# A change to a kernel

A Trainium2 kernel in Tile. Each change is traced through the code before it is run; then its result is given, and at the end why.

## The inputs

From the reference program:

~~~python
D_MODEL = 1024
BATCH = 1
SEQ = 1024
DEPTH = 2
N_MIXERS = 2
CONV_EXPAND = 2
CONV_WIDTH = D_MODEL * CONV_EXPAND
CONV_K = 3
HEAD_DIM = 64
HEADS_PER_GROUP = D_MODEL // HEAD_DIM
DILATED_GROUPS = ((128, 1), (512, 4), (2048, 16))
N_GROUPS = len(DILATED_GROUPS)
ATTN_WIDTH = HEADS_PER_GROUP * HEAD_DIM
QKV_COLS = N_GROUPS * 3 * ATTN_WIDTH
BLOCK = 128
N_BUCKETS = 32
MAX_DISTANCE = 2048
EPS = 1e-6
N_CONV_LAYERS = (DEPTH + 1) // 2
N_ATTN_LAYERS = DEPTH // 2
kernel_name = "hybrid_shortconv_dilated_attn_trunk"
_drawn_inputs = setup_inputs
def setup_inputs(seed: int = 0) -> dict:
    key = jax.random.key(seed)
    ks = jax.random.split(key, 12)
    f32 = jnp.float32
    nc, na = N_CONV_LAYERS, N_ATTN_LAYERS
    x = jax.random.normal(ks[0], (BATCH, SEQ, D_MODEL), f32)
    conv_norm = 1.0 + 0.1 * jax.random.normal(ks[1], (nc, D_MODEL), f32)
    conv_w_in = jax.random.normal(ks[2], (nc, D_MODEL, 4 * CONV_WIDTH), f32) * D_MODEL ** -0.5
    conv_w = jax.random.normal(ks[3], (nc, CONV_K, CONV_WIDTH), f32) * CONV_K ** -0.5
    conv_w_out = jax.random.normal(ks[4], (nc, CONV_WIDTH, D_MODEL), f32) * CONV_WIDTH ** -0.5
    attn_norm = 1.0 + 0.1 * jax.random.normal(ks[5], (na, D_MODEL), f32)
    attn_w_in = jax.random.normal(ks[6], (na, D_MODEL, QKV_COLS + ATTN_WIDTH), f32) * D_MODEL ** -0.5
    attn_q_gain = 1.0 + 0.1 * jax.random.normal(ks[7], (na, N_GROUPS, HEAD_DIM), f32)
    attn_k_gain = 1.0 + 0.1 * jax.random.normal(ks[8], (na, N_GROUPS, HEAD_DIM), f32)
    attn_w_out = jax.random.normal(ks[9], (na, ATTN_WIDTH, D_MODEL), f32) * ATTN_WIDTH ** -0.5
    rel_bias = 0.5 * jax.random.normal(ks[10], (N_BUCKETS, N_GROUPS * HEADS_PER_GROUP), f32)
    return {"x": x, "conv_norm": conv_norm, "conv_w_in": conv_w_in, "conv_w": conv_w,
            "conv_w_out": conv_w_out, "attn_norm": attn_norm, "attn_w_in": attn_w_in,
            "attn_q_gain": attn_q_gain, "attn_k_gain": attn_k_gain, "attn_w_out": attn_w_out,
            "rel_bias": rel_bias}
def setup_inputs(seed=0):
    import zlib
    import numpy as np
    out = dict(_drawn_inputs(seed))
    spreads = {}
    factors = {'attn_norm': 4.017, 'attn_q_gain': 8.0, 'attn_k_gain': 8.0}
    for name, (base, spread) in spreads.items():
        noise = np.random.default_rng([zlib.crc32(name.encode()), seed]).standard_normal(out[name].shape)
        drawn = base * np.exp(spread * noise) if base else spread * noise
        out[name] = __import__('jax').numpy.asarray(drawn.astype(out[name].dtype))
    for name, factor in factors.items():
        out[name] = (out[name] * factor).astype(out[name].dtype)
    return out
~~~

## The kernel

This version passes the check below. Parts that the changes do not touch are left out, as marked.

~~~python
import math
from contextlib import ExitStack, nullcontext
import numpy as np
import concourse.bass as bass
import concourse.tile as tile
from concourse import mybir
from concourse._compat import with_exitstack
F32 = mybir.dt.float32
F32R = mybir.dt.float32r
I32 = mybir.dt.int32
AF = mybir.ActivationFunctionType
OP = mybir.AluOpType
AX = mybir.AxisListType
PSUM = bass.MemoryType.PSUM
DRAM = bass.MemoryType.DRAM
P = 128
D = 1024
S = 1024
KT = D // P
HALF = 512
PAD = 64
E = 2048
NE = E // P
H = 16
HP = H // 2
G = 3
# ... lines 27 to 29 left out
def trunk(ctx: ExitStack, tc: tile.TileContext, a, out):
    nc = tc.nc
    consts = ctx.enter_context(tc.tile_pool(name="consts", bufs=1))
    dram = ctx.enter_context(tc.tile_pool(name="dram", bufs=1, space=DRAM))
# ... lines 34 to 44 left out
        raw = wp.tile([P, 1024], F32, name="wraw", tag="wraw", bufs=2)
        nc.sync.dma_start(raw, src)
        return raw
    def rsqrt(pool, src, n, name, y=None):
# ... lines 49 to 52 left out
        for _ in range(3):
# ... lines 54 to 60 left out
    cw = const("conv_w", [P, NE, 3])
    g2 = const("attn_norm", [P, KT])
# ... lines 63 to 65 left out
    ng2 = consts.tile([P, KT], F32, name="ng2")
# ... lines 67 to 74 left out
    sqacc = consts.tile([P, S], F32, name="sqacc")
# ... lines 76 to 79 left out
        ps = pool.tile([P, HALF], F32, name="st", tag="st")
# ... lines 81 to 84 left out
        cs = slice(hf * HALF, hf * HALF + HALF)
        pb = pool.tile([P, HALF], F32, name="st", tag="st")
# ... lines 87 to 97 left out
    x1d = dram.tile([KT, P, S], F32, name="x1d")
    vecd = dram.tile([G, H, 512], F32, name="vecd")
# ... lines 100 to 104 left out
    zd = dram.tile([HP, P, S], F32, name="zd")
    nld = dram.tile([HP, 2, S * 4], F32, name="nld")
    fd = dram.tile([HP, G, 2, S], F32, name="fd")
    ydc = dram.tile([2, NE, P, HALF], F32, name="ydc")
    ymd = dram.tile([5, 4, P, HALF], F32, name="ymd")
    def half(hf):
        return slice(hf * HALF, hf * HALF + HALF)
# ... lines 112 to 119 stand in the diff
            pool = sle if slot in "ef" else sl
            return pool.tile([P, 4, 2, HALF], F32R, name="blk" + slot, tag="blk" + slot)
        def ftile():
            t = fp.tile([P, HALF], F32, name="f", tag="f", bufs=12)
            return t
        def gtile():
            t = cp.tile([P, HALF], F32, name="g", tag="g", bufs=3)
            return t
        def raw_w(src, parts=1):
            t = wq.tile([P, 1024], F32, name="wr", tag="wr", bufs=2)
            for c in range(parts):
# ... lines 131 to 140 stand in the diff
            for kt in range(KT):
                xt = X[hf, kt] = ftile()
                if kt % 4 == 0:
                    B[kt // 4, hf] = block("abfg"[2 * hf + kt // 4])
                nc.sync.dma_start(xt, a["x"][hf, kt])
                if hf == 0 and kt < 4:
# ... lines 147 to 149 left out
                    cs = slice(c * HALF, c * HALF + HALF)
                    nc.sync.dma_start(raws[k][:, cs], a["conv_w_in"][0, k][:, cs])
                hi, lo = (B[kt // 4, hf][:, kt % 4, i] for i in range(2))
# ... lines 153 to 159 left out
        def square(hf, kt):
            cs = slice(hf * HALF, hf * HALF + HALF)
            xt = X[hf, kt]
            if kt == 0:
                nc.scalar.activation(sqacc[:, cs], xt, AF.Square)
            else:
                nc.scalar.activation(xt, xt, AF.Square)
                nc.vector.tensor_tensor(sqacc[:, cs], sqacc[:, cs], xt, op=OP.add)
        def mixed(T):
            def x_tile(hf, kt):
                t = ftile()
                nc.sync.dma_start(t, a["x"][hf, kt])
                return t
            def put(n, i, t):
                if i == 0:
                    T[n] = block(" dcef"[n])
                nc.scalar.activation(T[n][:, i, 0], t, AF.Copy)
                nc.vector.tensor_tensor(T[n][:, i, 1], t, T[n][:, i, 0].bitcast(F32), op=OP.subtract)
# ... lines 178 to 196 left out
            ps = cst.tile([P, HALF], F32, name="st", tag="st")
# ... lines 198 to 201 left out
        def row_spread(hf):
            cs = slice(hf * HALF, hf * HALF + HALF)
            rt = rts[hf]
            pb = cst.tile([P, HALF], F32, name="st", tag="st")
# ... lines 206 to 209 left out
        def tables(v):
# ... lines 211 to 215 left out
            def use():
                pv = cst.tile([P, HALF], F32, name="st", tag="st")
                nc.tensor.matmul(pv[:H], rel[:, v * H:(v + 1) * H], oh, start=True, stop=True)
                vs = ftile()[:H]
                nc.scalar.activation(vs, pv[:H], AF.Copy)
                nc.gpsimd.dma_start(vecd[v], vs)
# ... lines 222 to 244 stand in the diff
            yield w
            s1 = mix(r2[:, lo_], r2[:, up_], OP.add)
            s2 = mix(s1, r1[:, lo_], OP.subtract)
            w[6] = split_w(s2)
            yield w
            w[5] = split_w(s1)
            yield w
            s3 = mix(r1[:, lo_], r2[:, lo_], OP.subtract)
            w[7] = split_w(s3)
            yield w
            w[4] = split_w(r2[:, up_])
            yield w
            s4 = mix(r1[:, up_], s2, OP.subtract)
            w[3] = split_w(s4)
            yield w
        def product(ps, w, b, new, end, apart=True):
# ... lines 261 to 268 left out
        def copied(ps):
            t = ftile()
            nc.scalar.activation(t, ps, AF.Copy)
            return t
# ... lines 273 to 306 stand in the diff
            def vb_of(e):
                if e not in VB:
                    VB[e] = cp.tile([P, 2 + S], F32, name="vb", tag="vb")
# ... lines 310 to 330 stand in the diff
                for kt in range(KT):
                    w, b = W[k][kt // 4], B[kt // 4, hf]
                    ws = slice(kt % 4 * P, kt % 4 * P + P)
# ... lines 334 to 338 left out
                t = [cps.tile([P, HALF], F32, name="pp", tag="pp") for _ in range(2)]
# ... lines 340 to 347 left out
            def evac(e, k, hf, ps):
                cs = half(hf)
# ... lines 350 to 400 left out
            pairs = [(e, pr) for e in range(1, NE) for pr in range(2)][1:]
            NI = len(pairs)
            YB, YT = {}, {}
            slots = [(n, at) for n in range(NI - 2, NI + 4) for at in range(10 if n == NI else 7)]
            jobs = {}
            def plan(k, d, key, slot, i, src):
                t, k = {}, slots.index((NI - 1, 0)) + k
                def load():
                    t["f"] = ftile()
                    nc.sync.dma_start(t["f"], src)
                def split():
# ... lines 412 to 418 stand in the diff
                else:
                    rest2.append(split)
            rest2 = []
            for ks, d, key, slot in (((1, 2, 3, 4), YB, (0, 0), "a"), ((5, 5, 6, 7), YB, (1, 0), "b"),
# ... lines 423 to 427 left out
                for i, k in enumerate(ks):
                    plan(k, d, key, slot, i, ymd[key, i] if d is YT else
                         ydc[key[1], 4 * key[0] + i] if d is YB else ydc[key[0], 8 + 4 * key[1] + i])
            ym = {}
            def y_load(i, n):
                for key, hf, e in (((0, 0, i), (1, 1, i)), ((2, 1, i + 4),), (), ((3, 0, i + 4),))[n]:
                    ym[key] = ftile()
                    nc.sync.dma_start(ym[key], ydc[hf, e])
# ... lines 436 to 442 stand in the diff
                dts = (n - NI, n - NI + 4)
                v = {}
                def x_tile(c, hf):
                    t = v["t", c, hf] = ftile()
                    nc.sync.dma_start(t, a["x"][hf, dts[c]])
# ... lines 448 to 495 stand in the diff
                    return out_pair(n, w)
                e, pr = pairs[n]
                v = {}
# ... lines 499 to 542 stand in the diff
                for f in jobs.pop((n, at), ()):
                    f()
                if n >= NI:
                    return
                e, pr = pairs[n]
                for f, m in ((y_load, n - 9), (y_mix, n - 10)):
                    if at == 2 and 0 <= m < 16:
                        f(m // 4, m % 4)
                if at or pr:
                    return
                if 3 <= e < 6:
                    use.pop(e - 3)()
                if 2 <= e < 5:
# ... lines 556 to 662 stand in the diff
                pairs += [("qk",) + units[2 * m], ("qk",) + units[2 * m + 1]]
                pairs += [("z", 2 * (m // 3 - 1))] if m in (3, 6) else []
                pairs += [("v", 2 * m)]
            pairs += [("z", 4), ("z", 6)]
            def sources(p):
                if p[0] == "qk":
                    return [a["wqk"][p[1], p[2], i] for i in range(2)]
# ... lines 670 to 675 stand in the diff
                    space["t"] = block("c").rearrange("p a b c -> p (a b c)").bitcast(F32)
                return space["t"]
            def out_tile(which):
                return spare()[:, 2 * S + which * S:3 * S + which * S]
            due = {}
            def pair(n, w):
                p = pairs[n]
                kind = p[0]
                v, u = {}, {}
                def got(col, hf, t, ps=None):
                    cs = half(hf)
                    if kind == "qk":
                        if ps is not None:
                            t = copied(ps)
# ... lines 690 to 700 stand in the diff
                        g = units[p[1] + col][1]
                        if g == 0:
                            vt = vt.rearrange("p (x n b q) -> p n b x q", x=4, n=2, b=4)[:, hf]
                            t, r = (y.rearrange("p (b x q) -> p b x q", b=4, x=4) for y in (t, r))
                        elif g == 1:
# ... lines 706 to 722 left out
                def norm():
                    pst = cst.tile([P, HALF], F32, name="st", tag="st")
                    nc.tensor.matmul(pst[:, :64], swap, u["st"].rearrange("p w c -> p (w c)"), start=True, stop=True)
# ... lines 726 to 737 left out
                    for hf in range(2):
                        for which in range(2):
# ... lines 740 to 747 left out
                            else:
# ... lines 749 to 751 left out
                                raw, rb = (y.rearrange("p (s c) -> p s c", c=c) for y in (raw, rb))
# ... lines 753 to 766 left out
                if kind == "qk":
                    due[n + 2, 0] = [norm]
                elif kind == "v":
                    for i in range(4):
                        due[n + 2, i + 1] = [lambda i=i: turn(i // 2, i % 2)]
# ... lines 772 to 801 stand in the diff
                if (n, at) == (0, 4):
                    stats(cst, sm)
                elif n == 1 and 2 <= at < 6:
# ... lines 805 to 819 stand in the diff
            tc.tile_pool(name="sm", bufs=2, reuse_waits="tile") as sm, \
            tc.tile_pool(name="fbp", bufs=2, reuse_waits="tile") as fbp, \
            tc.tile_pool(name="ap", bufs=2, reuse_waits="tile") as ap, \
            tc.manual_schedule(engines={getattr(mybir.EngineType, e)
                                        for e in ("PE", "DVE", "Activation", "Pool", "SP")}):
        def parts_tile():
            t = ap.tile([P, 2, S], F32R, name="y2", tag="y2", bufs=7)
            return t
        QK, VS, SZ, y2, part, ml = {}, {}, {}, {}, {}, {}
# ... lines 829 to 833 left out
        def load_z(hp):
            SZ[hp] = ap.tile([P, S], F32, name="sz", tag="sz", bufs=2)
# ... lines 836 to 841 left out
        banks = [sp.tile([P, 4, P], F32, name="ps", tag=f"ps{i}") for i in range(4)]
# ... lines 843 to 872 left out
            def begin():
                u["nl"] = sm.tile([P, 8, 4], F32, name="nl", tag="nl", bufs=4)
# ... lines 875 to 1004 left out
            def add(w):
                nc.gpsimd.tensor_tensor(O[hp, 1], O[hp, 1], O[hp, w], op=OP.add)
            def gate():
                nc.vector.tensor_tensor(SZ[hp], O[hp, 1], SZ[hp], op=OP.mult)
            def high():
                y2[hp] = parts_tile()
                nc.scalar.activation(y2[hp][:, 0], SZ[hp], AF.Copy)
            def low():
                nc.vector.tensor_tensor(y2[hp][:, 1], SZ[hp], y2[hp][:, 0].bitcast(F32), op=OP.subtract)
# ... lines 1014 to 1100 left out
        def split(kt):
            W[kt] = parts_tile()
            nc.scalar.activation(W[kt][:, 0], raws[kt], AF.Copy)
# ... lines 1104 to 1110 left out
            t = scores() if name in ("ps", "pd") else ptp.tile([P, 4, P], F32, name=name, tag=name)
# ... lines 1112 to 1121 left out
        steps, at = [], {}
# ... lines 1123 to 1136 left out
        for i, (dt, hf) in enumerate(tiles):
# ... lines 1138 to 1149 left out
        for kt in range(KT):
# ... lines 1151 to 1197 left out
        def close(ps, dt, hf):
            x = acc[dt][:, half(hf)]
            nc.vector.tensor_tensor(x, ps, x, op=OP.add)
            nc.sync.dma_start(out[dt, :, half(hf)], x)
        last = ending["last"]
        add_sums()
        first = [(dt, hf, bank(name)) for (dt, hf), name in zip(tiles, ("po", "po", "pd", "pt", "pt"))]
        for dt, hf, ps in first:
# ... lines 1206 to 1209 left out
        for dt, hf, ps in first:
            dense(ps, (7,), dt, hf, False, True)
        last(1, 1)
        for dt, hf, ps in first[:2]:
            close(ps, dt, hf)
        last(1, 2)
        for dt, hf, ps in first[2:]:
            close(ps, dt, hf)
        turns[0] += 1
        for i, (dt, hf) in enumerate(tiles[5:]):
# ... lines 1220 to 1235 left out
        row = np.where(ok, t5_bucket(np.clip(step, 0, 128) * dil), 32)
# ... lines 1237 to 1281 left out
~~~

## The check

Each version is built for the chip and then run in the instruction-level simulator with its race detector on. The run must end, and the outputs must be finite and agree with the reference within bounds. A version can fail by a data race, a semaphore race, a deadlock, NaN or inf, wrong values, a read of memory that it has not written, or a refusal by the build. The simulator fills memory that was never written with NaN and refuses most reads of bytes that still belong to an earlier tile. Tile gives a tile its slot at its first write; tiles of one tag take their slots in the order in which the code first writes them, while other ready work may be reordered; a deadlock over slots is found when the kernel is built. The race detector takes semaphore waits and drains, with what follows from them, as order. Queue order serves between TensorE's matmuls and transposes, except in the row-tile case below; on another engine it does not order a compute instruction's write after an earlier compute instruction's read, whatever the distance. It also counts as data races, when nothing orders them, two engines on one PSUM bank and 32-partition quadrant, reads included; two matmuls from different row tiles of one tiling mode into one bank and quadrant; and two Pool instructions in which different Q7 cores both read or both write the same 16 partitions, the cores being counted from each operand's start partition. A wait on an engine's compute instruction covers its earlier compute instructions. Most reads of SBUF or PSUM bytes last written under another tensor's name are refused, padding included.

## Change 1, to the kernel above

~~~diff
--- before.py
+++ after.py
@@ -112,8 +112,7 @@
     with tc.tile_pool(name="wq", bufs=1) as wq, tc.tile_pool(name="sle", bufs=1) as sle, \
             tc.tile_pool(name="sl", bufs=1) as sl, \
             tc.tile_pool(name="fp", bufs=1, side="right") as fp, \
-            tc.tile_pool(name="pp", bufs=3, space=PSUM) as pp, tc.tile_pool(name="cps", bufs=4, space=PSUM) as cps, tc.tile_pool(name="cst", bufs=1, space=PSUM) as cst, \
-            tc.manual_schedule(engines={mybir.EngineType.PE}):
+            tc.tile_pool(name="pp", bufs=3, space=PSUM) as pp, tc.tile_pool(name="cps", bufs=4, space=PSUM) as cps, tc.tile_pool(name="cst", bufs=1, space=PSUM) as cst:
         R2 = sqacc
         B, X = {}, {}
         def block(slot):
@@ -131,10 +130,21 @@
                 cs = slice(c * 1024 // parts, (c + 1) * 1024 // parts)
                 nc.sync.dma_start(t[:, cs], src[:, cs])
             return t
+        queue, strict = [], [False]
+        def defer(n, f):
+            if strict[0]:
+                queue.append([n, f])
+            else:
+                f()
+        def tick():
+            due = [x for x in queue if x[0] <= 1]
+            queue[:] = [[n - 1, f] for n, f in queue if n > 1]
+            for _, f in due:
+                f()
         def split_w(src):
             t = wq.tile([P, 2, HALF], F32R, name="ws", tag="ws", bufs=8)
             nc.scalar.activation(t[:, 0], src, AF.Copy)
-            nc.vector.tensor_tensor(t[:, 1], src, t[:, 0].bitcast(F32), op=OP.subtract)
+            defer(1, lambda: nc.vector.tensor_tensor(t[:, 1], src, t[:, 0].bitcast(F32), op=OP.subtract))
             return t
         def load_x(hf):
             raws = {}
@@ -222,23 +232,43 @@
             return use
         def skew(v, h0):
             sk, w = ((sk0, 384), (sk1, 384), (sk2, 256))[v]
-            tc.keep_in_program_order(
-                nc.gpsimd.dma_start(sk[h0:h0 + 4].rearrange("h (i m) -> i h m", m=w + 1)[:, :, :w],
-                                    vecd[v, h0:h0 + 4][None, :, :w].to_broadcast([P, 4, w])))
+            nc.gpsimd.dma_start(sk[h0:h0 + 4].rearrange("h (i m) -> i h m", m=w + 1)[:, :, :w],
+                                    vecd[v, h0:h0 + 4][None, :, :w].to_broadcast([P, 4, w]))
         def prepare(s1_, s2_, plain=False):
             w = {}
             r1, r2 = raw_w(s1_, 2), raw_w(s2_, 2)
             lo_, up_ = slice(0, HALF), slice(HALF, 1024)
+            if strict[0]:
+                yield w
             if plain:
                 for dt, r in enumerate((r1, r2)):
                     for kh, cs in enumerate((lo_, up_)):
                         w[dt, kh] = split_w(r[:, cs])
-                        yield w
+                        if dt or kh:
+                            yield w
                 return
             def mix(x, y, op):
                 t = wq.tile([P, HALF], F32, name="sr", tag="sr", bufs=3)
                 nc.gpsimd.tensor_tensor(t, x, y, op=op)
                 return t
+            if strict[0]:
+                s1 = mix(r2[:, lo_], r2[:, up_], OP.add)
+                s2 = mix(s1, r1[:, lo_], OP.subtract)
+                w[1] = split_w(r1[:, lo_])
+                w[2] = split_w(r1[:, up_])
+                yield w
+                w[4] = split_w(r2[:, up_])
+                w[6] = split_w(s2)
+                s3 = mix(r1[:, lo_], r2[:, lo_], OP.subtract)
+                yield w
+                w[5] = split_w(s1)
+                yield w
+                w[7] = split_w(s3)
+                s4 = mix(r1[:, up_], s2, OP.subtract)
+                yield w
+                w[3] = split_w(s4)
+                yield w
+                return
             w[1] = split_w(r1[:, lo_])
             yield w
             w[2] = split_w(r1[:, up_])
@@ -273,34 +303,73 @@
         def added(ps, m):
             nc.vector.tensor_tensor(m, ps, m, op=OP.add)
             return m
-        def strassen(sources, pair, between, made, after=lambda: iter(()), strict=None):
-            w = [list(prepare(*sources[0]))[-1]]
+        def beat(made=None, steps=None, jobs=()):
+            done = made() if made else None
+            tick()
+            if steps is not None:
+                next(steps, None)
+            for f in jobs:
+                f()
+            if done:
+                done()
+        def strassen(sources, pair, between, made, after=None, begun=None, ahead=None, until=None):
+            w = {0: begun or list(prepare(*sources[0]))[-1]}
             made()
-            last = {}
+            last, gens = {}, {1: ahead}
+            def begin(n):
+                g = prepare(*sources[n]) if n < len(sources) else after() if after and n == len(sources) else iter(())
+                return g, next(g, None)
             for n in range(len(sources)):
+                if n == until:
+                    tick_all()
+                    strict[0] = False
+                    by_hand("PE")
                 now = pair(n, w[n])
-                nxt = prepare(*sources[n + 1]) if n + 1 < len(sources) else after()
                 order = ((1, now), (2, now), (4, last), (6, now), (5, now), (3, last), (7, now)) if 1 in now else (
                     ("a", now), (4, last), ("b", now), (3, last), ("c", now), ("d", now), ("e", now), ("f", now),
                     ("g", now), ("h", now))
-                if n == strict:
-                    ordered.__enter__()
-                for at, (name, who) in enumerate(order):
-                    if name in who:
-                        who[name]()
-                    between(n, at)
-                    got = next(nxt, None)
-                    if got is not None and len(w) == n + 1:
-                        w.append(got)
+                if strict[0]:
+                    if gens.get(n + 1) is None:
+                        gens[n + 1] = begin(n + 1)
+                    nxt, w[n + 1] = gens[n + 1]
+                    for at, (name, who) in enumerate(order):
+                        beat(who.get(name), nxt if 2 <= at < 7 else None, [lambda: between(n, at)])
+                        if at == 6 and (until is None or n + 1 < until):
+                            gens[n + 2] = begin(n + 2)
+                else:
+                    nxt = prepare(*sources[n + 1]) if n + 1 < len(sources) else iter(())
+                    for at, (name, who) in enumerate(order):
+                        done = who[name]() if name in who else None
+                        if done:
+                            done()
+                        between(n, at)
+                        got = next(nxt, None)
+                        if got is not None:
+                            w[n + 1] = got
                 last = now
             return last
+        def tick_all():
+            while queue:
+                tick()
         Y, WO = {}, {}
-        ordered = tc.manual_schedule(engines={mybir.EngineType.Activation})
-        def out_w(dt):
-            r = raw_w(a["conv_w_out"][dt, 1], 2)
-            for c in range(2):
-                yield split_w(r[:, c * HALF:c * HALF + HALF])
+        region = []
+        def by_hand(*engines):
+            if region:
+                region.pop().__exit__(None, None, None)
+            if engines:
+                region.append(tc.manual_schedule(engines={getattr(mybir.EngineType, e) for e in engines}))
+                region[0].__enter__()
+        def out_w(dts):
+            raw = {dt: raw_w(a["conv_w_out"][dt, 1], 2) for dt in dts}
+            yield
+            for n, dt in enumerate(dts):
+                WO[dt] = []
+                for c in range(2):
+                    WO[dt].append(split_w(raw[dt][:, c * HALF:c * HALF + HALF]))
+                    if n or c:
+                        yield
         with tc.tile_pool(name="rp", bufs=1, side="right") as rp, tc.tile_pool(name="cp", bufs=2, side="right") as cp:
+            by_hand("PE")
             R = rp.tile([P, S], F32, name="R")
             rel = cp.tile([33, G * H], F32, name="rel", tag="rel", bufs=1)
             VB, US, TS, SZ = {}, {}, {}, {}
@@ -310,21 +379,23 @@
                     nc.gpsimd.memset(VB[e][:, 0:2], 0.0)
                 return VB[e]
             def gate_z(e, hf, z):
+                SZ[e, hf] = z
                 nc.scalar.activation(z, z, AF.Silu)
-                nc.gpsimd.tensor_tensor(z, z, R[:, half(hf)], op=OP.mult)
-                SZ[e, hf] = z
+                defer(1, lambda: nc.gpsimd.tensor_tensor(z, z, R[:, half(hf)], op=OP.mult))
             def taps(e, hf):
-                t = gtile()
+                t = TS[e, hf] = gtile()
                 o, vb = hf * HALF, VB[e]
                 nc.scalar.activation(t, vb[:, o:o + HALF], AF.Copy, scale=cw[:, e, 0:1])
-                nc.vector.scalar_tensor_tensor(t, vb[:, o + 1:o + 1 + HALF], cw[:, e, 1:2], t, op0=OP.mult, op1=OP.add)
-                nc.vector.scalar_tensor_tensor(t, vb[:, o + 2:o + 2 + HALF], cw[:, e, 2:3], t, op0=OP.mult, op1=OP.add)
-                TS[e, hf] = t
+                def add():
+                    for i in (1, 2):
+                        nc.vector.scalar_tensor_tensor(t, vb[:, o + i:o + i + HALF], cw[:, e, i:i + 1], t, op0=OP.mult,
+                                                       op1=OP.add)
+                defer(1, add)
             def close(e, hf, b):
                 t = TS[e, hf]
                 nc.vector.tensor_tensor(t, b, t, op=OP.mult)
-                nc.gpsimd.tensor_tensor(t, t, SZ[e, hf], op=OP.mult)
-                nc.gpsimd.dma_start(ydc[hf, e], t)
+                defer(1, lambda: nc.gpsimd.tensor_tensor(t, t, SZ[e, hf], op=OP.mult))
+                defer(2, lambda: nc.gpsimd.dma_start(ydc[hf, e], t))
             W = {}
             def products(k, hf, pool=cps):
                 ps = pool.tile([P, HALF], F32, name="pp", tag="pp")
@@ -412,7 +483,8 @@
                     if i == 0:
                         d[key] = block(slot)
                     nc.scalar.activation(d[key][:, i, 0], t["f"], AF.Copy)
-                    nc.vector.tensor_tensor(d[key][:, i, 1], t["f"], d[key][:, i, 0].bitcast(F32), op=OP.subtract)
+                    defer(1, lambda: nc.vector.tensor_tensor(d[key][:, i, 1], t["f"], d[key][:, i, 0].bitcast(F32),
+                                                             op=OP.subtract))
                 jobs.setdefault(slots[min(k - 3, len(slots) - 1)], []).append(load)
                 if k < len(slots):
                     jobs.setdefault(slots[k], []).append(split)
@@ -436,7 +508,7 @@
             def y_mix(i, n):
                 t, x, y = ((1, 1, 0), (2, 2, 1), (0, 2, 0), (3, 3, 2))[n]
                 nc.vector.tensor_tensor(ym[t], ym[x], ym[y], op=OP.subtract)
-                nc.gpsimd.dma_start(ymd[n + 1, i], ym[t])
+                defer(1, lambda t=ym[t]: nc.gpsimd.dma_start(ymd[n + 1, i], t))
                 for old in ((), (1,), (0,), (2, 3))[n]:
                     ym.pop(old)
             def out_pair(n, w):
@@ -448,48 +520,51 @@
                 def put(c, hf, t, ps=None):
                     x = v["t", c, hf]
                     if ps is None:
-                        nc.gpsimd.tensor_tensor(t, t, x, op=OP.add)
+                        defer(1, lambda: nc.gpsimd.tensor_tensor(t, t, x, op=OP.add))
                     else:
                         t = x
                         nc.vector.tensor_tensor(t, ps, t, op=OP.add)
-                    nc.gpsimd.dma_start(x1d[dts[c], :, half(hf)], t)
+                    defer(2 if ps is None else 1, lambda: nc.gpsimd.dma_start(x1d[dts[c], :, half(hf)], t))
                 def plain(c, hf, kh):
                     if kh == 0:
                         v[c, hf] = (cps if c else pp).tile([P, HALF], F32, name="pp", tag="pp")
                         x_tile(c, hf)
                     product(v[c, hf], w[c, kh], YB[kh, hf], kh == 0, kh == 1, False)
                     if kh == 1:
-                        put(c, hf, None, v[c, hf])
+                        return lambda: put(c, hf, None, v[c, hf])
                 if n == NI:
                     return {name: lambda x=x: plain(*x) for name, x in zip("abcdefgh", (
                         (0, 0, 0), (1, 0, 0), (0, 0, 1), (1, 0, 1), (0, 1, 0), (1, 1, 0), (0, 1, 1), (1, 1, 1)))}
                 def p1():
                     v["x"] = pp.tile([P, HALF], F32, name="pp", tag="pp")
                     product(v["x"], w[1], YB[0, 0], True, True)
-                    v["m1"] = copied(v["x"])
                     x_tile(0, 0)
+                    return lambda: v.update(m1=copied(v["x"]))
                 def p2():
                     z = cps.tile([P, HALF], F32, name="pp", tag="pp")
                     product(z, w[2], YB[1, 0], True, True)
-                    put(0, 0, added(z, v["m1"]))
+                    return lambda: put(0, 0, added(z, v["m1"]))
                 def p6():
                     product(v["x"], w[6], YT[2], False, True)
-                    v["u2"] = copied(v["x"])
-                    x_tile(1, 1)
+                    return lambda: v.update(u2=copied(v["x"]))
                 def p5():
                     v["z"] = cps.tile([P, HALF], F32, name="pp", tag="pp")
                     product(v["z"], w[5], YT[1], True, True)
+                    x_tile(1, 1)
                 def p7():
                     product(v["x"], w[7], YT[3], False, True)
-                    put(1, 1, added(v["z"], copied(v["x"])))
                     x_tile(1, 0)
+                    def done():
+                        t = copied(v["x"])
+                        defer(1, lambda: put(1, 1, added(v["z"], t)))
+                    return done
                 def p4():
                     product(v["x"], w[4], YT[4], False, True)
-                    put(1, 0, None, v["x"])
                     x_tile(0, 1)
+                    return lambda: put(1, 0, None, v["x"])
                 def p3():
                     product(v["z"], w[3], YB[1, 1], False, True)
-                    put(0, 1, added(v["z"], v["u2"]))
+                    return lambda: put(0, 1, added(v["z"], v["u2"]))
                 return {1: p1, 2: p2, 3: p3, 4: p4, 5: p5, 6: p6, 7: p7}
             def pair(n, w):
                 if n >= NI:
@@ -499,44 +574,52 @@
                 def p1():
                     v["x"] = pp.tile([P, HALF], F32, name="pp", tag="pp")
                     product(v["x"], w[1], B[0, 0], True, True)
-                    v["m1"] = copied(v["x"])
+                    return lambda: v.update(m1=copied(v["x"]))
                 def p2():
                     z = cps.tile([P, HALF], F32, name="pp", tag="pp")
                     product(z, w[2], B[1, 0], True, True)
-                    c11 = added(z, v["m1"])
-                    if pr == 0:
-                        nc.gpsimd.tensor_tensor(c11, c11, R2[:, half(0)], op=OP.mult)
-                        US[e, 0] = c11
-                    else:
-                        nc.gpsimd.tensor_tensor(c11, c11, R[:, half(0)], op=OP.mult)
-                        gate_z(e, 0, c11)
+                    def done():
+                        c11 = added(z, v["m1"])
+                        defer(1, lambda: nc.gpsimd.tensor_tensor(c11, c11, (R if pr else R2)[:, half(0)], op=OP.mult))
+                        if pr == 0:
+                            US[e, 0] = c11
+                        else:
+                            defer(2, lambda: gate_z(e, 0, c11))
+                    return done
                 def p6():
                     product(v["x"], w[6], T[2], False, True)
-                    v["u2"] = copied(v["x"])
+                    return lambda: v.update(u2=copied(v["x"]))
                 def p5():
                     v["z"] = cps.tile([P, HALF], F32, name="pp", tag="pp")
                     product(v["z"], w[5], T[1], True, True)
                 def p7():
                     product(v["x"], w[7], T[3], False, True)
-                    v["c22"] = added(v["z"], copied(v["x"]))
+                    def done():
+                        v["c22"] = copied(v["x"])
+                        defer(1, lambda: added(v["z"], v["c22"]))
+                    return done
                 def p4():
                     product(v["x"], w[4], T[4], False, True)
-                    if pr == 0:
-                        nc.vector.tensor_tensor(vb_of(e)[:, 2:2 + HALF], v["x"], US[e, 0], op=OP.mult)
-                        taps(e, 0)
-                    else:
-                        close(e, 0, v["x"])
+                    def done():
+                        if pr == 0:
+                            nc.vector.tensor_tensor(vb_of(e)[:, 2:2 + HALF], v["x"], US[e, 0], op=OP.mult)
+                            defer(1, lambda: taps(e, 0))
+                        else:
+                            close(e, 0, v["x"])
+                    return done
                 def p3():
                     product(v["z"], w[3], B[1, 1], False, True)
-                    c12 = added(v["z"], v["u2"])
-                    if pr == 0:
-                        nc.gpsimd.tensor_tensor(c12, c12, R2[:, half(1)], op=OP.mult)
-                        nc.vector.tensor_tensor(vb_of(e)[:, 2 + HALF:2 + S], v["c22"], c12, op=OP.mult)
-                        taps(e, 1)
-                    else:
-                        nc.gpsimd.tensor_tensor(c12, c12, R[:, half(1)], op=OP.mult)
-                        gate_z(e, 1, c12)
-                        close(e, 1, v["c22"])
+                    def done():
+                        c12 = added(v["z"], v["u2"])
+                        defer(1, lambda: nc.gpsimd.tensor_tensor(c12, c12, (R if pr else R2)[:, half(1)], op=OP.mult))
+                        if pr == 0:
+                            defer(2, lambda: nc.vector.tensor_tensor(vb_of(e)[:, 2 + HALF:2 + S], v["c22"], c12,
+                                                                     op=OP.mult))
+                            defer(3, lambda: taps(e, 1))
+                        else:
+                            defer(2, lambda: gate_z(e, 1, c12))
+                            defer(4, lambda: close(e, 1, v["c22"]))
+                    return done
                 return {1: p1, 2: p2, 3: p3, 4: p4, 5: p5, 6: p6, 7: p7}
             use = {}
             def between(n, at):
@@ -556,107 +639,107 @@
                     use[e - 2] = tables(e - 2)
                 if e >= 4:
                     skew((e - 4) // 4, 4 * ((e - 4) % 4))
-            def first_out():
-                for dt in (0, 4):
-                    for w in out_w(dt):
-                        WO.setdefault(dt, []).append(w)
-                        yield None
+            first = list(prepare(a["conv_w_in"][1, 2], a["conv_w_in"][1, 3]))[-1]
+            by_hand("PE", "DVE", "Activation", "Pool", "SP")
+            strict[0] = True
             last_out = strassen([[a["conv_w_in"][e, 2 * pr + i] for i in range(2)] for e, pr in pairs] +
                                 [[a["conv_w_out"][i, 0], a["conv_w_out"][i + 4, 0], i == 0] for i in range(4)],
-                                pair, between, lambda: next(mix), first_out, NI - 1)
+                                pair, between, lambda: next(mix), lambda: out_w((0, 4)), first)
         with tc.tile_pool(name="ev", bufs=1, side="right", reuse_waits="tile") as ev, tc.tile_pool(name="xb", bufs=1, side="right", reuse_waits="tile") as xb, \
                 tc.tile_pool(name="sm", bufs=2, side="right", reuse_waits="tile") as sm:
             nc.gpsimd.memset(ev.tile([P, PAD], F32, name="even2", tag="even2"), 0.0)
             nc.vector.tensor_scalar(ng2, g2, -1.0, None, op0=OP.mult)
             nc.vector.tensor_scalar(gain8, gain, -0.125, None, op0=OP.mult)
-            def parts_of(dst, i, src, scale=None):
-                hi, lo = dst[:, i, 0], dst[:, i, 1]
-                if scale is None:
-                    nc.scalar.activation(hi, src, AF.Copy)
-                    nc.vector.tensor_tensor(lo, src, hi.bitcast(F32), op=OP.subtract)
-                else:
-                    nc.scalar.activation(hi, src, AF.Copy, scale=scale)
-                    nc.vector.scalar_tensor_tensor(lo, src, scale, hi.bitcast(F32), op0=OP.mult, op1=OP.subtract)
             def x1_tile(hf, kt):
                 t = ftile()
                 nc.sync.dma_start(t, x1d[kt, :, half(hf)])
                 return t
             B, T, V1, V3 = {}, {}, {}, {}
-            ps, kept = {}, {}
+            ps, part = {}, {}
             def chunk(hf, dt, q):
                 if q == 0:
                     ps[dt, hf] = pp.tile([P, HALF], F32, name="pp", tag="pp")
                 product(ps[dt, hf], WO[dt][q], Y[hf, q], q == 0, q == 1, False)
             def row(hf, dt):
                 cs, i = half(hf), dt % 4
-                x1 = ftile()
-                nc.sync.dma_start(x1, x1d[dt, :, cs])
+                x1 = part[dt, hf]
                 nc.vector.tensor_tensor(x1, ps[dt, hf], x1, op=OP.add)
-                nc.gpsimd.dma_start(x1d[dt, :, cs], x1)
-                if hf == 0:
-                    if i == 0:
-                        B[dt // 4, 0] = block("ef"[dt // 4])
-                    parts_of(B[dt // 4, 0], i, x1, g2[:, dt:dt + 1])
-                    if dt < 4:
-                        kept[i] = x1
-                    elif dt == 7:
-                        nc.vector.scalar_tensor_tensor(V1[3], x1, g2[:, dt:dt + 1], V1[3], op0=OP.mult, op1=OP.subtract)
-                elif dt < 4:
-                    if i == 0:
-                        T[1] = block("d")
-                    t = V1[i] = ftile()
-                    nc.vector.tensor_tensor(t, x1, kept[i], op=OP.subtract)
-                    nc.scalar.activation(t, t, AF.Copy, scale=g2[:, i:i + 1])
-                    parts_of(T[1], i, t)
+                def one():
+                    nc.gpsimd.dma_start(x1d[dt, :, cs], x1)
+                    if hf == 0:
+                        if i == 0:
+                            B[dt // 4, 0] = block("ef"[dt // 4])
+                        dst, src, scale = B[dt // 4, 0], x1, g2[:, dt:dt + 1]
+                    elif dt < 4:
+                        if i == 0:
+                            T[1] = block("d")
+                        t = V1[i] = ftile()
+                        nc.vector.scalar_tensor_tensor(t, x1, g2[:, dt:dt + 1], V3[i], op0=OP.mult, op1=OP.subtract)
+                        dst, src, scale = T[1], t, None
+                    else:
+                        if i == 0:
+                            T[2] = xb.tile([P, 4, 2, HALF], F32R, name="xb", tag="xb")
+                        t = V1[i]
+                        nc.vector.scalar_tensor_tensor(t, x1, g2[:, dt:dt + 1], t, op0=OP.mult, op1=OP.subtract)
+                        dst, src, scale = T[2], t, None
+                    high(dst, i, src, scale)
+                    if (hf, dt) == (0, 7):
+                        low(dst, i, src, scale)
+                    else:
+                        defer(1, lambda: low(dst, i, src, scale))
+                    if hf == 0 and dt < 4:
+                        V3[i] = ftile()
+                        nc.scalar.activation(V3[i], x1, AF.Copy, scale=g2[:, dt:dt + 1])
+                    elif hf and dt >= 4:
+                        defer(1, lambda: nc.vector.tensor_tensor(V3[i], V1[i], V3[i], op=OP.subtract))
+                    elif (hf, dt) == (0, 7):
+                        defer(1, lambda: nc.vector.scalar_tensor_tensor(V1[3], x1, g2[:, dt:dt + 1], V1[3], op0=OP.mult,
+                                                                        op1=OP.subtract))
+                    if dt == 0:
+                        nc.scalar.activation(sqacc[:, cs], x1, AF.Square)
+                    else:
+                        sq = ftile()
+                        nc.scalar.activation(sq, x1, AF.Square)
+                        defer(1, lambda: nc.gpsimd.tensor_tensor(sqacc[:, cs], sqacc[:, cs], sq, op=OP.add))
+                if (hf, dt) == (0, 7):
+                    one()
                 else:
-                    if i == 0:
-                        T[2] = xb.tile([P, 4, 2, HALF], F32R, name="xb", tag="xb")
-                    t = V1[i]
-                    nc.vector.scalar_tensor_tensor(t, x1, g2[:, dt:dt + 1], t, op0=OP.mult, op1=OP.subtract)
-                    parts_of(T[2], i, t)
-                    t = V3[i] = kept[i]
-                    nc.vector.scalar_tensor_tensor(t, t, ng2[:, i:i + 1], V1[i], op0=OP.mult, op1=OP.add)
-                if dt == 0:
-                    nc.scalar.activation(sqacc[:, cs], x1, AF.Square)
+                    defer(1, one)
+            def high(dst, i, src, scale=None):
+                if scale is None:
+                    nc.scalar.activation(dst[:, i, 0], src, AF.Copy)
                 else:
-                    sq = ftile()
-                    nc.scalar.activation(sq, x1, AF.Square)
-                    nc.gpsimd.tensor_tensor(sqacc[:, cs], sqacc[:, cs], sq, op=OP.add)
+                    nc.scalar.activation(dst[:, i, 0], src, AF.Copy, scale=scale)
+            def low(dst, i, src, scale=None):
+                hi, lo = dst[:, i, 0], dst[:, i, 1]
+                if scale is None:
+                    nc.vector.tensor_tensor(lo, src, hi.bitcast(F32), op=OP.subtract)
+                else:
+                    nc.vector.scalar_tensor_tensor(lo, src, scale, hi.bitcast(F32), op0=OP.mult, op1=OP.subtract)
+            def parts_of(dst, i, src, scale=None):
+                high(dst, i, src, scale)
+                defer(1, lambda: low(dst, i, src, scale))
             def third(i):
                 if i == 0:
                     T[3] = block("g")
                 parts_of(T[3], i, V3[i])
             def fourth(i):
-                if i == 0:
-                    T[4] = block("a")
                 t, kt = V1[3] if i == 3 else x1_tile(0, i + 4), i + 4
+                def split():
+                    if 4 not in T:
+                        T[4] = block("a")
+                    parts_of(T[4], i, t)
                 if i < 3:
-                    nc.vector.scalar_tensor_tensor(t, t, g2[:, kt:kt + 1], V1[i], op0=OP.mult, op1=OP.subtract)
-                parts_of(T[4], i, t)
+                    defer(3, lambda: nc.vector.scalar_tensor_tensor(t, t, g2[:, kt:kt + 1], V1[i], op0=OP.mult,
+                                                                    op1=OP.subtract))
+                defer(4 if i < 3 else 1, split)
             def lower(i):
-                if i == 0:
-                    B[1, 1] = block("b")
-                parts_of(B[1, 1], i, x1_tile(1, i + 4), g2[:, i + 4:i + 5])
-            chunk(0, 0, 0)
-            last_out[4]()
-            chunk(0, 0, 1)
-            for f in rest2[:2]:
-                f()
-            last_out[3]()
-            for f in rest2[2:]:
-                f()
-            for i in range(4):
-                for hf, dt in ((0, i), (0, i + 4), (1, i), (1, i + 4)) if i == 0 else (
-                        (0, i), (1, i), (1, i + 4), (0, i + 4)):
-                    for q in range(2) if (dt, hf) != (0, 0) else ():
-                        chunk(hf, dt, q)
-                    row(hf, dt)
-                    if dt == i and hf == (i > 0) and i < 3:
-                        for d in (i + 1, i + 5):
-                            WO[d] = list(out_w(d))
-                    elif (hf, dt) == (1, 7):
-                        for j in range(3):
-                            third(j)
+                t = x1_tile(1, i + 4)
+                def split():
+                    if i == 0:
+                        B[1, 1] = block("b")
+                    parts_of(B[1, 1], i, t, g2[:, i + 4:i + 5])
+                defer(3, split)
             units = [(hp, g) for hp in range(HP) for g in range(G)]
             pairs = []
             for m in range(12):
@@ -670,6 +753,37 @@
                 if p[0] == "v":
                     return [a["wv"][units[p[1] + i]] for i in range(2)]
                 return [a["wz"][p[1] + i] for i in range(2)]
+            order = []
+            for i in range(4):
+                for hf, dt in ((0, i), (0, i + 4), (1, i), (1, i + 4)) if i == 0 else (
+                        (0, i), (1, i), (1, i + 4), (0, i + 4)):
+                    order += [(hf, dt, 0), (hf, dt, 1)]
+            def load_part(hf, dt):
+                part[dt, hf] = ftile()
+                nc.sync.dma_start(part[dt, hf], x1d[dt, :, half(hf)])
+            load_part(0, 0)
+            for n, (hf, dt, q) in enumerate(order):
+                def made():
+                    chunk(hf, dt, q)
+                    if q:
+                        return lambda: row(hf, dt)
+                jobs = []
+                if n % 2 == 0 and n + 2 < len(order):
+                    jobs.append(lambda: load_part(*order[n + 2][:2]))
+                if n % 8 == 0:
+                    nxt = out_w((n // 8 + 1, n // 8 + 5)) if n < 24 else prepare(*sources(pairs[0]))
+                    w0 = next(nxt)
+                if n == 1:
+                    jobs += rest2[:2]
+                elif n == 2:
+                    jobs += rest2[2:]
+                elif n >= 30:
+                    jobs.append(lambda: third(n - 30))
+                beat(made, nxt if 2 <= n % 8 < 7 else None, jobs)
+                if n < 2:
+                    beat(last_out[(4, 3)[n]])
+            ahead = prepare(*sources(pairs[1]))
+            ahead = ahead, next(ahead)
             space = {}
             def spare():
                 if not space:
@@ -690,11 +804,13 @@
                         u[col, hf] = t
                         if "st" not in u:
                             u["st"] = sm.tile([P, 2, 32], F32, name="st", tag="st")
-                        sq = ftile()
-                        nc.scalar.activation(sq, t, AF.Square)
-                        nc.vector.tensor_reduce(out=u["st"][:, col, hf * 16:(hf + 1) * 16],
-                                                in_=sq.rearrange("p (c q) -> p c q", q=32), op=OP.add, axis=AX.X,
-                                                apply_transpose=True)
+                        def square():
+                            sq = ftile()
+                            nc.scalar.activation(sq, t, AF.Square)
+                            defer(1, lambda: nc.vector.tensor_reduce(
+                                out=u["st"][:, col, hf * 16:(hf + 1) * 16], in_=sq.rearrange("p (c q) -> p c q", q=32),
+                                op=OP.add, axis=AX.X, apply_transpose=True))
+                        defer(1, square)
                     elif kind == "v":
                         vt = spare()[:, col * S:col * S + S]
                         eng, t, r = (nc.vector, ps, R1[:, cs]) if ps is not None else (nc.gpsimd, t, R1[:, cs])
@@ -772,30 +888,31 @@
                 def p1():
                     v["x"] = pp.tile([P, HALF], F32, name="pp", tag="pp")
                     product(v["x"], w[1], B[0, 0], True, True)
-                    v["m1"] = copied(v["x"])
+                    return lambda: v.update(m1=copied(v["x"]))
                 def p2():
                     z = cps.tile([P, HALF], F32, name="pp", tag="pp")
                     product(z, w[2], B[1, 0], True, True)
-                    got(0, 0, added(z, v["m1"]))
+                    return lambda: got(0, 0, added(z, v["m1"]))
                 def p6():
                     product(v["x"], w[6], T[2], False, True)
-                    v["u2"] = copied(v["x"])
+                    return lambda: v.update(u2=copied(v["x"]))
                 def p5():
                     v["z"] = cps.tile([P, HALF], F32, name="pp", tag="pp")
                     product(v["z"], w[5], T[1], True, True)
                 def p7():
                     product(v["x"], w[7], T[3], False, True)
-                    got(1, 1, added(v["z"], copied(v["x"])))
+                    def done():
+                        t = copied(v["x"])
+                        defer(1, lambda: got(1, 1, added(v["z"], t)))
+                    return done
                 def p4():
                     product(v["x"], w[4], T[4], False, True)
-                    got(1, 0, None, v["x"])
+                    return lambda: got(1, 0, None, v["x"])
                 def p3():
                     product(v["z"], w[3], B[1, 1], False, True)
-                    got(0, 1, added(v["z"], v["u2"]))
+                    return lambda: got(0, 1, added(v["z"], v["u2"]))
                 return {1: p1, 2: p2, 3: p3, 4: p4, 5: p5, 6: p6, 7: p7}
             def between(n, at):
-                if (n, at) == (2, 0):
-                    ordered.__exit__(None, None, None)
                 if 7 * n + at in rest:
                     for f, i in rest[7 * n + at]:
                         f(i)
@@ -805,15 +922,16 @@
                     spread(at % 2, ms2 if at < 4 else rtok, cst)
                 for f in due.pop((n, at), ()):
                     f()
-            rest = {0: [(third, 3)], 1: [(fourth, 0)], 3: [(fourth, 1)], 4: [(fourth, 2)], 6: [(fourth, 3)],
-                    7: [(lower, 0)], 8: [(lower, 1)], 10: [(lower, 2)], 11: [(lower, 3)]}
-            last = strassen([sources(p) for p in pairs], pair, between, lambda: None)
-            last[4]()
-            last[3]()
+            rest = {0: [(third, 2)], 1: [(third, 3), (fourth, 0)], 2: [(fourth, 1)], 3: [(fourth, 2)], 4: [(fourth, 3)],
+                    5: [(lower, 0)], 6: [(lower, 1)], 7: [(lower, 2)], 8: [(lower, 3)]}
+            last = strassen([sources(p) for p in pairs], pair, between, lambda: None, None, w0, ahead, 2)
+            for i in (4, 3):
+                last[i]()()
             for n in range(len(pairs), len(pairs) + 2):
                 for at in range(7):
                     for f in due.pop((n, at), ()):
                         f()
+            by_hand()
     wp = ctx.enter_context(tc.tile_pool(name="wp", bufs=4, reuse_waits="tile"))
     with tc.tile_pool(name="sp", bufs=1, space=PSUM) as sp, tc.tile_pool(name="ptp", bufs=2, space=PSUM) as ptp, \
             tc.tile_pool(name="opp", bufs=2, space=PSUM) as opp, \
~~~

### Trace

1. Hunks in order.
 - Pools: the whole-section PE `manual_schedule` goes; regions now come from `by_hand`.
 - `queue`, `strict`, `defer`, `tick` are new; the low half in `split_w` is deferred by one beat.
 - `skew` loses `keep_in_program_order`.
 - `prepare` gains a strict branch: tag `ws` (bufs=8), tag `sr` (bufs=3), split order 1, 2, 4, 6, 5, 7, 3.
 - `beat` and a new `strassen`; products return a `done` closure for their evacuation. `out_w` loads two raws first.
 - `gate_z`, `taps`, `close`, `plan`, `y_mix`, `out_pair`, `pair`: evacuations and Pool/DVE work deferred by 1 to 4 beats, on tags `f`, `g`, `vb`, `pp` and, in `plan`, the `blk` tags.
 - `by_hand("PE", "DVE", "Activation", "Pool", "SP")` before the first `strassen`.
 - Output rows: `part`, `order`, `load_part`, V3 recomputed.
 - Second `strassen`, with `until=2`; `ordered` is gone.

2. Late binding of closures. Does `made` in the row loop see a later `hf, dt, q`? It and the `done` it returns are both called inside the same `beat(made, ...)`. `jobs.append(lambda: third(n - 30))` is also run in that beat. In `row`, `dst, src, scale` are locals of one call of `one`. `y_mix` binds `t=ym[t]` before the `pop`. No stale name here.

3. Tag `sr`, 3 slots. Within a pair, s1, s2 and s3 take the three slots, and s4 takes that of s1 again. s4 is written at at=5. The last reader of s1 is the deferred subtract of `split_w(s1)`, queued at at=4. It is issued by `tick()` at at=5, and `tick()` stands before `next(steps, None)`. The slot is released by instructions that come earlier in program order. Closed.

4. When are the new splits issued? In trip n=0, `gens.get(1)` is None, so `begin(1)` calls `next` once and stops at `if strict[0]: yield w`, after the loads. `beat(who.get(name), nxt if 2 <= at < 7 else None, ...)` then gives five steps:
 - at=2: s1, s2, w1', w2'
 - at=3: w4', w6', s3
 - at=4: w5'
 - at=5: w7', s4
 - at=6: w3'

 The products run as at=0 p1, at=1 p2, at=2 p4 of `last`, at=3 p6, at=4 p5, at=5 p3 of `last`, at=6 p7.

5. Do eight `ws` slots hold this when Activation keeps program order? The `ws` count for n=0, where `last` is empty and `first` brought seven tiles w1 to w7:
 - after p1, p2: old 4, 6, 5, 7, 3 = 5; at=2 adds two: 7.
 - at=3, p6 frees one: old 4 plus new 4 = 8.
 - at=4, p5 frees one: old 3 plus new 5 = 8.
 - at=5 frees nothing: old 7, 4, 3 plus new 6 = 9. So w7' waits for p7, the PE product of at=6.
 - at=6, p7 frees w7: old 4, 3 plus new 7 = 9. So w3' waits for another release.

 This counts any free slot as usable, which is the kindest allocation.

6. Is the wait at at=5 already fatal? The w7' copy on Activation waits for p7. p7 accumulates into `v["x"]` after `u2=copied(v["x"])`, which is the `done` of the at=3 beat and stands earlier on Activation. Its w7 operand came with `first`. p7 can run, so Activation is only delayed.

7. The wait at at=6. Only w4 and w3 of pair 0 and the seven new tiles are live. The new ones are read from n=1 on. The earliest reader in PE order that could release an old tile is `(4, last)` at n=1, at=2: `product(v["x"], w[4], T[4], False, True)`. In front of it stand p1 and p2 of pair 1, which could release w1' or w2'. Does that save it? p1 of pair 1 is at n=1, at=0; it takes another `pp` tile and reads w1', already written, with its deferred low half issued at the n=0, at=3 tick. p1 can therefore run ahead of the blocked w3' and free w1'. The estimate that w4 must be the one released is too strict: with free-pool slots w3' can take the slot of w1', and Activation moves on.

8. Correction carried on, in steady state. Trip n=1 starts with w3, w4 of pair 0 and seven of pair 1. After p1, p2 and p4 of pair 0: old 4, 6, 5, 7, 3 plus w3 of pair 0 = 6; at=2 makes 8. At=3 after p6: 7 plus w4' = 8, and w6' needs p5 (at=4), which has its w5 and a fresh `cps` tile. At=4: w5' needs p3 of pair 0 (at=5), whose `z` was read by the DVE add at n=1, at=0. At=5: w7' needs p7 (at=6), which needs the `u2` copy of at=3. At=6: w3' needs p1 of pair 2. All look one product ahead only, if any freed slot may serve.

9. Does the slot come from any freed one, or in turn? If in turn, tile j takes the slot of tile j-8. Within a pair the strict order is 1, 2, 4, 6, 5, 7, 3. With `first` in the order 1, 2, 6, 5, 7, 4, 3 as tiles 0 to 6, pair 1 is 7 to 13: w3' is tile 13 on tile 5, which is w4 of pair 0. Its reader is p4 at n=1, at=2, which accumulates into `v["x"]`. That needs `v["c22"] = copied(v["x"])`, the `done` of p7 at n=0, at=6. `beat` runs `next(steps, None)` before `done()`, so on Activation the w3' copy stands in front of that copy. A cycle then: the w3' copy waits for p4, p4 for the c22 copy, and that copy for the w3' copy in its queue. For pair 2, w6' (tile 17) sits on tile 9, w4 of pair 1, and closes a similar cycle through `u2`.

10. So the order of reuse decides this hazard. The scheduler is described as allocating slots from a free pool, at the first write, which is the kinder reading; yet a pool that reuses the oldest release in program order behaves the same as step 8, since w1' is released before w4 in PE order.

11. Other places. Raw tiles `wr`, 2 slots: `begin(n + 2)` at at=6 loads both after `w[3]`'s mix, while the deferred subtracts on raw rows were issued by at=4; closed. For out pairs with `plain`, the fourth `split_w` reads a raw at at=5, its subtract ticks at at=6 before `begin`; closed. Across n=NI the order has ten places, and `begin(n + 2)` fires at at=6 after all five steps; closed. Row phase and second `strassen`: `fourth` defers its block "a" writes past PE's readers of YB and past those of `Y[0, 0]`, which holds that slot after it; SP loads into `f` (12 slots) cannot be totalled, since parts of the holders are left out.

12. Weighing. Program order now binds five engines while evacuations stand behind the next splits in `beat`, with `ws` one tile short (9 wanted, 8 held). Every wait found crosses from Activation to a later PE product; it resolves under free reuse, and those of step 9 close into a cycle under reuse in turn. No race or wrong value was found; Tile supplies the semaphores for moved instructions. The forecast is a deadlock over slots found at the build, most likely on `ws`, with a pass as the alternative.

Verdict before the run: it deadlocks (chance of passing: 42 in 100).

### Result

The version read memory that it had not written, or went out of bounds.

~~~text
RuntimeError: Attempt to read data for sbuf tensor blkb_6717 (id: 868) accessed memory that's potentially conflicting with
  - blkb_5719 (line 120, id: 748)
~~~

## Trying a fix

The message names a `blkb` tile read where the bytes still belong to the earlier `blkb_5719`. The late `block("b")` user in print is `B[1, 1]` in `lower`, so `blkb_6717` is likely that tile. Count second-`strassen` beats as 7n+at. `rest` puts `(lower, 3)` at beat 8; the new `defer(3, split)` runs at the tick of beat 11, and `parts_of`, now deferring its low half, issues that at the tick of beat 12. Beat 12 is n=1, at=5: p3 of pair 0, reading `B[1, 1]`. `beat` calls `made()` before `tick()`, so PE reads `[:, 3, 1]` ahead of its write. The low half must be issued by beat 11. Shortening `lower`'s delay keeps the beat between the halves. `fourth` ends at tick 8 against p4 at beat 9, and `third` at tick 2 against p7 at 6, so neither slips.

~~~diff
--- before.py
+++ after.py
@@ -740,5 +740,5 @@
                         B[1, 1] = block("b")
                     parts_of(B[1, 1], i, t, g2[:, i + 4:i + 5])
-                defer(3, split)
+                defer(2, split)
             units = [(hp, g) for hp in range(HP) for g in range(G)]
             pairs = []
~~~

The last split now runs at tick 10 and its low half at tick 11, before p3 at beat 12, so Tile sees the write first. Slot "b" is first written at tick 7, after the row products. The copy may wait sooner for its load; about nine of twelve `f` tiles are live at beat 8, so no forward slot wait is expected. A pass is likelier than not; a race or a second early read hidden behind this stop remains possible. Chance of passing: 66 in 100.

The patched version passed the check.

The run confirms that starting the `lower` splits one beat sooner removes the early read, which bears out the likely tile identity; it was not run on a chip. The patch cures the fault: `beat` stays as it was, and the deferral of the low half is kept. It gives up one beat between the load and the copy in the four `lower` calls. The body of `product` is among the left-out lines. That it reads `[:, 3, 1]` is borne out by the run: the low half written for `lower(3)` is the only write of that block that the patch moves from behind p3 to ahead of it. The pass does not test the `f` tile estimate separately.

## Why change 1 failed

What decides the case is the check's rule that most reads of SBUF or PSUM bytes last written under another tensor's name are refused, p3's here among them. A wait supplied by Tile cannot help: p3, `product(v["z"], w[3], B[1, 1], False, True)`, is issued before the write it needs, so there is no earlier write of those bytes in the new tile for it to wait on.

In the passing kernel `lower(3)` stood at key 11 of `rest`, and `parts_of` wrote both halves at once. A chip would be harmed: the code puts the matmul ahead of the write, so it would multiply stale residuals (not run).

The trace in hindsight. Step 11 went wrong. It took up the tail with "`fourth` defers its block "a" writes past PE's readers of YB" and never visited `lower`, whose deferral is one line: `defer(3, split)`. Whether the new `rest` table still met the first use of `B[1, 1]` was left unchecked. Adding 8 + 3 + 1, and seeing that `done = made() if made else None` stands above `tick()`, would have shown it. Step 11 also places the fourth `split_w` of a plain pair one beat late: under `if dt or kh` the step at at=2 issues two splits, so the fourth comes at at=4 and its subtract ticks at at=5; its conclusion stands.

The cycle of step 9 needs slots reused in turn. Allocation is described as coming from a free pool, and step 8 had shown the waits resolving under it. Step 12 still forecast a deadlock. The message is of a read, not of a build cycle, and the patched version passed with the `ws` and `sr` pools untouched, so the forecast deadlock is not there. Step 12's "No race or wrong value was found" rests on a tail that was not traced.

To carry over. When writes are moved behind a beat-counting queue, add start beat, every nested delay and the place of the tick within the beat, and compare the sum for the last write of each block with the beat of the first read that needs it.
